# A change to a kernel

A Trainium2 kernel in Tile for eight cores. Each change is traced through the code before it is run; then its result is given, and at the end why.

## The inputs

From the reference program:

~~~python
D_MODEL = 1024
BATCH = 1
SEQ = 512
DEPTH = 2
CHUNK = 64
N_EVEN = (DEPTH + 1) // 2
N_ODD = DEPTH // 2
D_FF = 2816
DEEPNORM_ALPHA = (2 * DEPTH) ** 0.25
DEEPNORM_BETA = (8 * DEPTH) ** -0.25
LN_EPS = 1e-5
NEG_INF = -1e30
ATT_HEAD_DIM = 64
ATT_WIDTH = 3 * D_MODEL // 4
ATT_HEADS = ATT_WIDTH // ATT_HEAD_DIM
N_PREV_CHUNKS = 8
N_BAND = N_PREV_CHUNKS + 1
REL_CLIP = 128
SSM_WIDTH = D_MODEL - ATT_WIDTH
SSM_GROUP = 16
SSM_GROUPS = SSM_WIDTH // SSM_GROUP
SSM_STATE = 64
DT_MIN = 1e-3
DT_MAX = 1e-1
POOL_WINDOWS = (2, 4, 8, 16)
POOL_WIDTH = D_MODEL // 2
POOL_GROUP = POOL_WIDTH // len(POOL_WINDOWS)
SGU_WIDTH = D_MODEL - POOL_WIDTH
SGU_CHUNK = 128
SGU_HEADS = 4
SGU_HEAD_DIM = SGU_WIDTH // SGU_HEADS
AB_IN = 3 * ATT_WIDTH + SSM_WIDTH
CD_IN = POOL_WIDTH + 2 * SGU_WIDTH
kernel_name = 'hybrid_chunk_causal_encoder'
_first_inputs = setup_float32
_narrow_inputs = setup_float32
~~~

The reference program's inputs, by name, type and shape, before any split over the cores:

~~~text
x: bfloat16 [1, 512, 1024]
ln_g: bfloat16 [2, 3, 1024]
ln_b: bfloat16 [2, 3, 1024]
ffn_w_gate: bfloat16 [2, 2, 1024, 2816]
ffn_w_up: bfloat16 [2, 2, 1024, 2816]
ffn_w_down: bfloat16 [2, 2, 2816, 1024]
ab_w_in: bfloat16 [1, 1024, 2560]
ab_w_out: bfloat16 [1, 1024, 1024]
att_rel_bias: bfloat16 [1, 12, 257]
ssm_a_re: bfloat16 [1, 16, 64]
ssm_a_im: bfloat16 [1, 16, 64]
ssm_log_dt: bfloat16 [1, 16]
ssm_b_re: bfloat16 [1, 16, 64, 16]
ssm_b_im: bfloat16 [1, 16, 64, 16]
ssm_c_re: bfloat16 [1, 16, 16, 64]
ssm_c_im: bfloat16 [1, 16, 16, 64]
ssm_d: bfloat16 [1, 256]
ssm_w_glu: bfloat16 [1, 256, 256]
ssm_b_glu: bfloat16 [1, 256]
cd_w_in: bfloat16 [1, 1024, 1536]
cd_w_out: bfloat16 [1, 1024, 1024]
pool_w: bfloat16 [1, 4, 128, 128]
pool_scale: bfloat16 [1, 512]
sgu_ln_g: bfloat16 [1, 512]
sgu_ln_b: bfloat16 [1, 512]
sgu_w_s: bfloat16 [1, 4, 128, 128]
sgu_b_s: bfloat16 [1, 4, 128]
~~~

## The kernel

This version passes the check below. Parts that the changes do not touch are left out, as marked.

~~~python
import math
import ml_dtypes
import numpy as np
import concourse.bass as bass
import concourse.tile as tile
from concourse import mybir
BF = mybir.dt.bfloat16
F32 = mybir.dt.float32
I32 = mybir.dt.int32
A = mybir.AluOpType
AF = mybir.ActivationFunctionType
AX = mybir.AxisListType
GROUPS = [list(range(8))]
C8 = ("core_a", "core_b", "hbm")
C4 = ("core_a", "core_b")
ALPHA = 4.0 ** 0.25
EPS = 1e-5
MM = 0.135
GELU_C = 0.044715
MAGIC_RS = 1596981248.0
RS_C1 = -3.1110700464892465
RS_C0 = 4.351137150897514
RS_K = 0.44643571478281596
SYNC = mybir.DependencyInfo(mybir.DependencyClass.Sync, mybir.DependencyReason.DATA)
NEG = -1e30
TWO_PI = 2.0 * math.pi
MW = (128, 128, 96)
MO = (0, 128, 256)
# ... lines 29 to 50 left out
def _tables():
# ... lines 52 to 57 left out
    for g, w in enumerate((2, 4, 8, 16)):
# ... lines 59 to 65 left out
        band[g, :, 2] = (s - 128 > q - w).astype(np.float32)
    return c0.astype(bf), band.reshape(4 * 128, 384).astype(bf), inv
def kernel(tc: tile.TileContext, ins: dict, outs: list) -> None:
    nc = tc.nc
    V, S, G, PE, SY = nc.vector, nc.scalar, nc.gpsimd, nc.tensor, nc.sync
# ... lines 71 to 76 left out
    ext_d = nc.dram_tensor("rel_ext", [2, 384], BF)
    ext3_d = nc.dram_tensor("rel_ext3", [3, 384], BF)
    ins = {k: v[tuple(slice(None) for _ in v.shape)] for k, v in ins.items()}
    def bc(ap, shape):
        return ap.to_broadcast(shape)
    with (
        tc.sbuf_pool(name="wts", bufs=1) as wp,
        tc.sbuf_pool(name="work", bufs=2) as sp,
        tc.psum_pool(name="ps", bufs=8) as pp,
    ):
        uid = [0]
        def T(shape, dt=F32, tag=None, bufs=None):
            uid[0] += 1
            kw = {} if bufs is None else {"bufs": bufs}
            return sp.tile(shape, dt, name=f"{tag}_{uid[0]}", tag=tag, **kw)
        def W(shape, dt=BF, name=None):
            return wp.tile(shape, dt, name=name)
        def PS(shape, dt=F32):
            uid[0] += 1
            return pp.tile(shape, dt, name=f"ps_{uid[0]}", tag="ps")
        c0 = W([128, 384], name="c0")
        x_sb = T([128, 4, 1024], BF, "fall", 1)
        xv = ins["x"][0].rearrange("(b p) f -> p b f", p=128)
        wg, wu, wd = {}, {}, {}
        def gu_loads(l, j):
            i = 2 * l + j
            wg[i] = T([128, 8, 352], BF, "wg", 3)
            wu[i] = T([128, 8, 352], BF, "wu", 3)
            out = []
            for w, src in ((wg[i], ins["ffn_w_gate"]), (wu[i], ins["ffn_w_up"])):
                v = src[l, j].rearrange("(b p) f -> p b f", p=128)
                for s in range(2):
                    out.append(lambda w=w, v=v, s=s: SY.dma_start(out=w[:, 4 * s:4 * s + 4, :], in_=v[:, 4 * s:4 * s + 4, :]))
            return out
        def d_loads(l, j):
            i = 2 * l + j
            wd[i] = T([128, 3, 1024], BF, "wd", 3)
            src = ins["ffn_w_down"][l, j]
            w = wd[i]
            return [
                lambda: SY.dma_start(out=w[:, 0:2, :], in_=src[0:256].rearrange("(b p) f -> p b f", p=128)),
                lambda: SY.dma_start(out=w[0:96, 2, :], in_=src[256:352]),
            ]
        S.dma_start(out=c0[:], in_=c0_d[:, :])
        SY.dma_start(out=x_sb[:, 0:2, :], in_=xv[:, 0:2, :])
        for f in gu_loads(0, 0):
            f()
        SY.dma_start(out=x_sb[:, 2:4, :], in_=xv[:, 2:4, :])
        for f in d_loads(0, 0):
            f()
        lnr = W([96, 128], name="lnr")
        SY.dma_start(out=lnr[0:48, :], in_=ins["ln_g"].rearrange("l j (b p) -> (l j b) p", p=128))
        SY.dma_start(out=lnr[48:96, :], in_=ins["ln_b"].rearrange("l j (b p) -> (l j b) p", p=128))
        sa = W([128, 3], name="sa")
        G.dma_start(out=sa[:, 0:1], in_=ins["ssm_a_re"][0].rearrange("g (p o) -> (g p) o", o=1))
        G.dma_start(out=sa[:, 1:2], in_=ins["ssm_a_im"][0].rearrange("g (p o) -> (g p) o", o=1))
        for g in range(2):
            G.dma_start(out=sa[64 * g:64 * g + 64, 2:3], in_=ins["ssm_log_dt"][0:1, g:g + 1].to_broadcast([64, 1]))
        bcp = W([128, 2, 16], name="bcp")
        ccp = W([32, 2, 64], name="ccp")
        for n, (bk, ck) in enumerate((("ssm_b_re", "ssm_c_re"), ("ssm_b_im", "ssm_c_im"))):
            G.dma_start(out=bcp[:, n, :], in_=ins[bk][0].rearrange("g p h -> (g p) h"))
            G.dma_start(out=ccp[:, n, :], in_=ins[ck][0].rearrange("g h p -> (g h) p"))
        gmask = W([32, 2], name="gmask")
        G.dma_start(out=gmask[:], in_=gm_d[:, :])
        dcol = W([32, 2], name="dcol")
        G.dma_start(out=dcol[:, 0:1], in_=ins["ssm_d"].rearrange("o (p q) -> (o p) q", q=1))
        G.dma_start(out=dcol[:, 1:2], in_=ins["ssm_b_glu"].rearrange("o (p q) -> (o p) q", q=1))
        pid = nc.partition_id()
        grp = nc.s_assert_within(pid >> 1, 0, 3, skip_runtime_bounds_check_because="the core index is below 8")
        odd = nc.s_assert_within(pid - (grp << 1), 0, 1, skip_runtime_bounds_check_because="the core index is below 8")
        shr = nc.s_assert_within(grp * 3 + 1, 0, 10, skip_runtime_bounds_check_because="the core index is below 8")
        own = nc.s_assert_within(grp * 3 + odd * 2, 0, 11, skip_runtime_bounds_check_because="the core index is below 8")
        rel = ins["att_rel_bias"][0]
        g3 = nc.s_assert_within(grp * 3, 0, 9, skip_runtime_bounds_check_because="the core index is below 8")
        G.dma_start(out=ext3_d[:, 0:257], in_=rel[bass.ds(g3, 3), :])
        G.dma_start(out=ext3_d[:, 257:384], in_=rel[bass.ds(g3, 3), 256:257].to_broadcast([3, 127]))
        G.dma_start(out=ext_d[0:1, :], in_=ext3_d[1:2, :])
        G.dma_start(out=ext_d[1:2, :], in_=ext3_d[bass.ds(odd * 2, 1), :])
        wgl = W([32, 8, 32], name="wgl")
        G.dma_start(out=wgl[:], in_=ins["ssm_w_glu"][0].rearrange("(r p) f -> p r f", p=32))
        hk = W([128, 2, 2, 128], name="hk")
        for i in range(2):
            for dl in range(2):
                G.dma_start(
                    out=hk[:, i, dl, :],
                    in_=bass.AP(tensor=ext_d[:, :].tensor, offset=i * 384 + 1 + 128 * dl, ap=[[1, 128], [1, 128]]),
                )
        crow = W([1, 2, 128], name="crow")
        G.dma_start(out=crow[:], in_=ext_d[:, 256:384])
        abi = W([128, 8, 384], name="abi")
        av = ins["ab_w_in"][0].rearrange("(b p) f -> p b f", p=128)
        abo = W([128, 1024], name="abo")
        cdi = W([128, 8, 192], name="cdi")
        cv = ins["cd_w_in"][0].rearrange("(b p) f -> p b f", p=128)
        cdo_p = []
        cdo = W([128, 1024], name="cdo")
        plw = W([64, 128], name="plw")
        pls = W([128, 1], name="pls")
        band = W([128, 384], name="band")
        invc = W([64, 512], F32, name="invc")
        wsr = W([128, 128], name="wsr")
        bsr = W([1, 128], name="bsr")
        sgb = W([128, 2, 64], name="sgb")
        def ab_loads():
            out = []
            def ld(lo, n, src):
                out.append(lambda: SY.dma_start(out=abi[:, :, lo:lo + n], in_=av[:, :, bass.ds(src, n)]))
            ld(0, 32, pid * 32 + 2304)
            ld(32, 32, shr * 64 + odd * 32 + 1536)
            ld(64, 64, own * 64 + 1536)
            ld(128, 64, shr * 64)
            ld(192, 64, own * 64)
            ld(256, 64, shr * 64 + 768)
            ld(320, 64, own * 64 + 768)
            wo = ins["ab_w_out"][0]
            out.append(lambda: SY.dma_start(out=abo[0:32, :], in_=wo[bass.ds(pid * 32 + 768, 32), :]))
            out.append(lambda: SY.dma_start(out=abo[32:64, :], in_=wo[bass.ds(shr * 64 + odd * 32, 32), :]))
            out.append(lambda: SY.dma_start(out=abo[64:128, :], in_=wo[bass.ds(own * 64, 64), :]))
            return out
        def cd_loads():
            cdo_p.append(T([128, 1024], BF, "fall", 1))
            return [
                lambda: SY.dma_start(out=cdi[:, :, 0:64], in_=cv[:, :, bass.ds(pid * 64, 64)]),
                lambda: SY.dma_start(out=cdi[:, :, 64:128], in_=cv[:, :, bass.ds(pid * 64 + 1024, 64)]),
                lambda: SY.dma_start(out=cdi[:, :, 128:192], in_=cv[:, :, bass.ds(pid * 64 + 512, 64)]),
                lambda: SY.dma_start(out=wsr[:], in_=ins["sgu_w_s"][0, 0]),
                lambda: SY.dma_start(out=band[:], in_=band_d[bass.ds(grp * 128, 128), :]),
                lambda: SY.dma_start(out=plw[:], in_=ins["pool_w"][0, 0]),
                lambda: SY.dma_start(out=pls[:], in_=ins["pool_scale"].rearrange("o (p q) -> (o p) q", q=1)),
                lambda: SY.dma_start(out=invc[:], in_=inv_d[bass.ds(grp, 1), :].to_broadcast([64, 512])),
                lambda: SY.dma_start(out=bsr[:], in_=ins["sgu_b_s"][0]),
                lambda: SY.dma_start(out=sgb[:, 0, :], in_=ins["sgu_ln_g"].to_broadcast([128, 64])),
                lambda: SY.dma_start(out=sgb[:, 1, :], in_=ins["sgu_ln_b"].to_broadcast([128, 64])),
                lambda: SY.dma_start(out=cdo_p[0][:], in_=ins["cd_w_out"][0, bass.ds(grp * 128, 128), :]),
                lambda: SY.dma_start(out=cdo[64:128, :], in_=ins["cd_w_out"][0, bass.ds(pid * 64 + 512, 64), :]),
            ]
        queue = []
        mark = [None]
        def paced(n=1):
            for _ in range(min(n, len(queue))):
                for f in queue.pop(0):
                    tc.add_manual_dep(f().ins, mark[0].ins.name, SYNC, reason="load order")
        ident, onesm, jm = c0[:, 0:128], c0[:, 128:256], c0[:, 256:384]
        one1 = W([1, 256], name="one1")
        V.memset(one1[:], 1.0)
        ones64 = W([128, 64], name="ones64")
        V.memset(ones64[:], 1.0)
        hpi = W([128, 1], F32, name="hpi")
        V.memset(hpi[:], math.pi / 2)
        warm = W([128, 256], name="warm")
        V.memset(warm[:], 0.0)
        def keep_warm(n):
            pw = PS([64, 256])
            for _ in range(n):
                PE.matmul(pw[:], ones64[:], warm[:], start=True, stop=True)
        xT, y32, recv = {}, {}, {}
        def load_x(h):
            xT[h] = [T([128, 8, 4, 32], BF, f"xT{h}{q}", 1) for q in range(2)]
            for i in range(2):
                tb = 2 * h + i
                for q in range(2):
                    pt = PS([128, 4, 128], BF)
                    for b in range(4):
                        PE.transpose(pt[:, b, :], x_sb[:, tb, 128 * (4 * q + b):128 * (4 * q + b) + 128], ident)
                    dst = xT[h][q][:, 4 * i:4 * i + 4, :, :].rearrange("p r b t -> p b r t")
                    src = pt[:].rearrange("p b (r t) -> p b r t", r=4)
                    if q == 0:
                        V.tensor_copy(dst, src)
                    else:
                        S.copy(dst, src)
            y32[h] = T([128, 8, 32], F32, f"y32{h}")
            for q in range(2):
                G.tensor_copy(y32[h][:, 4 * q:4 * q + 4, :], xT[h][q][:, bass.ds(pid, 1), :, :].rearrange("p o b t -> p (o b) t"))
        lnT = W([128, 96], F32, name="lnT")
        def load_ln():
            lnp = PS([128, 96], BF)
            PE.transpose(lnp[:], lnr[:], ident[0:96, 0:96])
            V.tensor_scalar(out=lnT[:, 0:48], in0=lnp[:, 0:48], scalar1=RS_K, scalar2=None, op0=A.mult)
            V.tensor_copy(lnT[:, 48:96], lnp[:, 48:96])
        ring = []
        def exchange(stream, out_ap, in_ap, **pat):
            n = 1 if ring else 16
            ring.append(n)
            with tc.collective(replica_groups=GROUPS, shared_outs=[out_ap], sems=n, stream=stream) as cc:
                r = cc.sems[0]
                inc = cc.remote_dma_broadcast_einops(out_ap, in_ap, remote_sem=r, **pat)
                cc.wait_inc(r, inc, acquire=[out_ap])
        rank, after = {0: (2, 0, 0), 1: (2, 0, 1), 2: (0, 2)}, {}
        def project_out(h, pieces):
            part = [T([128, 8, 4, 32], BF, f"part{h}{c}", 1) for c in range(2)]
            recv[h] = [T([128, 8, 128], BF, f"recv{h}{c}", 1) for c in range(2)]
            n = len(pieces)
            pst = [PS([128, 2, 256]) for _ in range(4)]
            def mm(q, b, ks):
                for k in ks:
                    lw, rhs = pieces[k]
                    PE.matmul(pst[q][:, b, :], lw(2 * q + b), rhs, start=(k == 0), stop=(k == n - 1))
            if n > 1:
                for q in range(4):
                    mm(q, 0, range(n - 1))
                yield 4 * (n - 1) * MM, 0.0
            for c in range(2):
                for q in (2 * c, 2 * c + 1):
                    mm(q, 0, [n - 1])
                for q in (2 * c, 2 * c + 1):
                    mm(q, 1, range(n))
                    o = 2 * (q % 2)
                    dst = part[c][:, :, o:o + 2, :].rearrange("p s b t -> p b s t")
                    src = pst[q][:].rearrange("p b (s t) -> p b s t", s=8)
                    if q % 2 == 0:
                        S.copy(dst, src)
                    else:
                        V.tensor_copy(dst, src)
                exchange(f"p{h}{c}", recv[h][c][:], part[c][:].rearrange("p s b t -> p s (b t)"), rearrange="R p S f -> S p R f")
                if c == 1:
                    rank[h] = (0, h)
                yield (2 + 2 * n) * MM, 1.2 * c
        def rsqrt(var, shape, tag):
            yi = T(shape, I32, tag + "yi")
            V.tensor_scalar(out=yi[:], in0=var.bitcast(I32), scalar1=-0.5, scalar2=MAGIC_RS, op0=A.mult, op1=A.add)
            y = yi[:].bitcast(F32)
            t1 = T(shape, F32, tag + "t1")
            t2 = T(shape, F32, tag + "t2")
            t3 = T(shape, F32, tag + "t3")
            t4 = T(shape, F32, tag + "t4")
            V.tensor_tensor(t1[:], y, y, op=A.mult)
            V.tensor_tensor(t2[:], t1[:], var, op=A.mult)
            V.scalar_tensor_tensor(out=t3[:], in0=t2[:], scalar=RS_C1, in1=t2[:], op0=A.add, op1=A.mult)
            V.scalar_tensor_tensor(out=t4[:], in0=t3[:], scalar=RS_C0, in1=y, op0=A.add, op1=A.mult)
            return t4[:]
        def tail(h, idx, scale):
            final = idx == 5
# ... lines 310 to 313 left out
            for c in range(2):
# ... lines 315 to 317 left out
                V.scalar_tensor_tensor(
                    out=v[:, bs, :].rearrange("p b t -> p (b t)"), in0=acc[:, c, :], scalar=scale / ALPHA,
                    in1=y32[h][:, bs, :].rearrange("p b t -> p (b t)"), op0=A.mult, op1=A.add)
                S.activation(vv[:, bs, 1, :], v[:, bs, :], AF.Square)
                V.tensor_copy(vv[:, bs, 0, :], v[:, bs, :])
# ... lines 323 to 325 left out
            mean = T([128, 32], F32, "lnmean")
            S.copy(mean[:], st[:, 0:32])
            tm = T([128, 8, 32], F32, "lntm")
            G.tensor_tensor(tm[:], v[:], bc(mean[:].unsqueeze(1), [128, 8, 32]), op=A.subtract)
            tg = T([128, 8, 32], F32, "lntg")
            gcol = lnT[:, 8 * idx:8 * idx + 8]
            bcol = lnT[:, 48 + 8 * idx:56 + 8 * idx]
            G.tensor_tensor(tg[:], tm[:], bc(gcol.unsqueeze(2), [128, 8, 32]), op=A.mult)
            m2 = T([128, 32], F32, "lnm2")
            V.tensor_tensor(m2[:], mean[:], mean[:], op=A.mult)
            var = T([128, 32], F32, "lnvar")
            V.scalar_tensor_tensor(out=var[:], in0=st[:, 32:64], scalar=EPS / (ALPHA * ALPHA), in1=m2[:], op0=A.add, op1=A.subtract)
            yield 0.3, 0.8
            rs = rsqrt(var[:], [128, 32], "ln")
            yn = T([128, 8, 32], F32, "lnyn")
            yb = [T([128, 4, 32], BF, f"yb{h}{c}") for c in range(2)]
            if final:
                fin = T([32, 1024], BF, "fin", 1)
                fall = [T([32, 8, 512], BF, "wg", 3) for c in range(2)]
            else:
                xT[h] = [T([128, 8, 4, 32], BF, f"xT{h}{c}", 1) for c in range(2)]
            for c in range(2):
                bs = slice(4 * c, 4 * c + 4)
                V.tensor_tensor(yn[:, bs, :], tg[:, bs, :], bc(rs.unsqueeze(1), [128, 4, 32]), op=A.mult)
                V.tensor_tensor(yb[c][:], yn[:, bs, :], bc(bcol[:, bs].unsqueeze(2), [128, 4, 32]), op=A.add)
                if not final:
                    exchange(f"g{h}{c}", xT[h][c][:].rearrange("p r b t -> p r (b t)"), yb[c][:].rearrange("p b t -> p (b t)"), repeat="R p f -> S p R f")
            if final:
                yield 0.0, 1.4
                for c in range(2):
# ... lines 356 to 359 left out
                    if c == 0:
                        V.tensor_copy(fin[:, cs], pf[:].rearrange("p b d -> p (b d)"))
                    else:
                        S.copy(fin[:, cs], pf[:].rearrange("p b d -> p (b d)"))
                    exchange(f"g{h}{c}", fall[c][:], fin[:, cs], repeat="R p f -> S p R f")
                    SY.dma_start(out=of[256 * h:256 * h + 256, cs].rearrange("(r t) f -> t r f", t=32), in_=fall[c][:])
                return
            y32[h] = T([128, 8, 32], F32, f"y32{h}")
            G.tensor_tensor(y32[h][:], yn[:], bc(bcol.unsqueeze(2), [128, 8, 32]), op=A.add)
            rank[h] = after[h]
            yield 0.0, 4.0
        def xk(h, k):
            n = 8 // len(xT[h])
            return xT[h][k // n][:, :, k % n, :]
        def ffn(h, i):
            hid = T([128, 3, 256], BF, f"hid{h}", 1)
            for m in range(3):
                ps = [PS([128, 256]) for _ in range(2)]
                for u, w in enumerate((wg[i], wu[i])):
                    for k in range(8):
                        PE.matmul(ps[u][0:MW[m], :], w[:, k, MO[m]:MO[m] + MW[m]], xk(h, k), start=(k == 0), stop=(k == 7))
                    if u == 0:
                        sg = T([128, 256], F32, "sg")
                        mark[0] = S.activation(sg[0:MW[m]], ps[0][0:MW[m], :], AF.Silu)
                    else:
                        V.tensor_tensor(hid[0:MW[m], m, :], sg[0:MW[m]], ps[1][0:MW[m], :], op=A.mult)
                    yield 8 * MM, 0.0
            w = wd[i]
            pieces = [
                (lambda d, m=m: w[0:MW[m], m, 128 * d:128 * d + 128], hid[0:MW[m], m, :]) for m in range(3)
            ]
            yield from project_out(h, pieces)
        prep = {}
        def prepare_ssm():
            bbd = W([128, 2, 32], name="bbd")
            G.memset(bbd[:], 0.0)
            pa = W([128, 3], F32, name="pa")
            V.tensor_copy(pa[:], sa[:])
            cols = W([128, 40], F32, name="ssmcols")
            n = [0]
            def col():
                n[0] += 1
                return cols[:, n[0] - 1:n[0]]
            def tt(a, b, op):
                o = col()
                V.tensor_tensor(o, a, b, op=op)
                return o
            are, aim = pa[:, 0:1], pa[:, 1:2]
            dt = col()
            S.activation(dt, pa[:, 2:3], AF.Exp)
            e = tt(dt, are, A.mult)
            mag = col()
            S.activation(mag, e, AF.Exp)
            ang = tt(dt, aim, A.mult)
            MAGIC = 12582912.0
            TURN = 6.2831850
            HI = 6.28125
            MID = float(np.float32(TWO_PI - HI))
            LO = TWO_PI - HI - MID
            k0 = col()
            V.tensor_scalar(out=k0, in0=ang, scalar1=1.0 / TWO_PI, scalar2=MAGIC, op0=A.mult, op1=A.add)
            V.tensor_scalar(out=k0, in0=k0, scalar1=MAGIC, scalar2=None, op0=A.subtract)
            r0 = ang
            for cst in (HI, MID, LO):
                o = col()
                V.scalar_tensor_tensor(out=o, in0=k0, scalar=-cst, in1=r0, op0=A.mult, op1=A.add)
                r0 = o
            r0t = col()
            V.tensor_scalar(out=r0t, in0=r0, scalar1=1.0 / TWO_PI, scalar2=None, op0=A.mult)
            V.tensor_scalar(out=r0t, in0=r0t, scalar1=0.5, scalar2=-0.5, op0=A.min, op1=A.max)
            yield 0.0, 2.0
            def sincos(r, ab, so, co):
                S.activation(so, r, AF.Sin, scale=TURN)
                S.activation(ab, r, AF.Abs)
                S.activation(co, ab, AF.Sin, scale=-TURN, bias=hpi[:])
            sn, cs = col(), col()
            sincos(r0t, col(), sn, cs)
            abre = tt(mag, cs, A.mult)
            abim = tt(mag, sn, A.mult)
            nr = col()
            V.tensor_scalar(out=nr, in0=abre, scalar1=1.0, scalar2=None, op0=A.subtract)
            den = tt(tt(are, are, A.mult), tt(aim, aim, A.mult), A.add)
            rden = col()
            V.reciprocal(rden, den)
            cre = tt(tt(tt(nr, are, A.mult), tt(abim, aim, A.mult), A.add), rden, A.mult)
            cim = tt(tt(tt(abim, are, A.mult), tt(nr, aim, A.mult), A.subtract), rden, A.mult)
            yield 0.0, 2.0
            for n_, (s0, s1, op) in enumerate(((cre, cim, A.subtract), (cre, cim, A.add))):
                a0, a1 = (0, 1) if n_ == 0 else (1, 0)
                p0 = T([128, 16], F32, "bbp", 1)
                V.tensor_scalar(out=p0[:], in0=bcp[:, a1, :], scalar1=s1, scalar2=None, op0=A.mult)
                for g in range(2):
                    r = slice(64 * g, 64 * g + 64)
                    V.scalar_tensor_tensor(out=bbd[r, n_, 16 * g:16 * g + 16], in0=bcp[r, a0, :], scalar=s0[r], in1=p0[r], op0=A.mult, op1=op)
            bb = bbd
            cbd = T([32, 2, 2, 64], BF, "cbd", 1)
            V.tensor_tensor(
                cbd[:], bc(ccp[:].unsqueeze(2), [32, 2, 2, 64]),
                bc(gmask[:].unsqueeze(1).unsqueeze(3), [32, 2, 2, 64]), op=A.mult)
            pb = PS([32, 2, 128], BF)
            for n_ in range(2):
                PE.transpose(pb[:, n_, :], bb[:, n_, :], ident)
            bbT = W([32, 2, 128], name="bbT")
            V.tensor_copy(bbT[:], pb[:])
            pc = PS([128, 2, 32], BF)
            for n_ in range(2):
                PE.transpose(pc[:, n_, :], cbd[:, n_, :, :].rearrange("p g s -> p (g s)"), ident[0:32, 0:32])
            cT = W([128, 3, 32], name="cT")
            V.tensor_copy(cT[:, 0, :], pc[:, 0, :])
            V.tensor_scalar(out=cT[:, 1:3, :], in0=pc[:], scalar1=-1.0, scalar2=None, op0=A.mult)
            dg = W([32, 32], name="dg")
            dcf = W([32, 2], F32, name="dcf")
            V.tensor_copy(dcf[:], dcol[:])
            V.tensor_scalar(out=dg[:], in0=ident[0:32, 0:32], scalar1=dcf[:, 0:1], scalar2=None, op0=A.mult)
            hb = W([32, 1], F32, name="hb")
            V.tensor_scalar(out=hb[:], in0=dcf[:, 1:2], scalar1=0.5, scalar2=None, op0=A.mult)
            yield 0.0, 2.0
            tio = T([128, 512], F32, "pr", 1)
            G.iota(tio[:], pattern=[[1, 512]], base=0, channel_multiplier=0, allow_small_or_imprecise_dtypes=True)
            ph = T([128, 512], F32, "w0", 1)
            V.tensor_scalar(out=ph[:], in0=tio[:], scalar1=r0t, scalar2=None, op0=A.mult)
            kk = T([128, 512], F32, "w1", 1)
            V.tensor_scalar(out=kk[:], in0=ph[:], scalar1=MAGIC, scalar2=MAGIC, op0=A.add, op1=A.subtract)
            yield 0.0, 2.0
            r1 = T([128, 512], F32, "wr", 1)
            V.tensor_tensor(r1[:], ph[:], kk[:], op=A.subtract)
            sinT = W([128, 512], F32, name="sinT")
            cosT = W([128, 512], F32, name="cosT")
            sincos(r1[:], kk[:], sinT[:], cosT[:])
            magT = W([128, 256], F32, name="magT")
            S.activation(magT[:], tio[:, 0:256], AF.Identity, scale=0.0, bias=mag)
            prep.update(bbT=bbT, cT=cT, dg=dg, hb=hb, sinT=sinT, cosT=cosT, magT=magT)
            for i in range(2):
                V.memset(hk[0:64, i, 0, 0:64], NEG)
        def prepare_cd():
            pw = PS([128, 128], BF)
            PE.transpose(pw[:], wsr[:], ident)
            wt0 = T([128, 128], BF, "wt0", 1)
            V.tensor_copy(wt0[:], pw[:])
            wsT = W([128, 128], name="wsT")
            G.affine_select(out=wsT[:], in_=wt0[:], pattern=[[1, 128]], compare_op=A.is_ge, fill=0.0, base=0, channel_multiplier=-1)
            yield 0.1, 0.0
            pp_ = PS([128, 64], BF)
            PE.transpose(pp_[:], plw[:], ident[0:64, 0:64])
            plsf = W([128, 1], F32, name="plsf")
            V.tensor_copy(plsf[:], pls[:])
            plT = W([128, 64], name="plT")
            S.mul(plT[:], pp_[:], plsf[:])
            yield 0.1, 1.0
            for c in range(2):
                pc = PS([64, 512])
                PE.matmul(pc[:], plT[:], cdo_p[0][:, 512 * c:512 * c + 512], start=True, stop=True)
                S.copy(cdo[0:64, 512 * c:512 * c + 512], pc[:])
                yield 0.3, 1.0
            wsTk = W([128, 128], name="wsTk")
            S.mul(wsTk[:], wsT[:], RS_K * math.sqrt(512.0))
            prep.update(wsT=wsT, wsTk=wsTk)
# ... lines 517 to 519 left out
        def mixer_ab(h):
# ... lines 521 to 524 left out
            tr = T([128, 256], BF, "vtr")
            S.copy(tr[:], pv[:])
            uT = tr[0:32, :]
            yield 8 * MM, 0.0
# ... lines 529 to 534 left out
            for n_ in range(2):
                PE.matmul(pbu[:, n_, :], prep["bbT"][:, n_, :], uT, start=True, stop=True)
            c_, s_ = prep["cosT"][:, qs], prep["sinT"][:, qs]
            w0 = T([128, 2, 256], F32, "w0", 1)
            w1 = T([128, 2, 256], F32, "w1", 1)
            V.tensor_tensor(w1[:], pbu[:], bc(s_.unsqueeze(1), [128, 2, 256]), op=A.mult)
            V.tensor_tensor(w0[:], pbu[:], bc(c_.unsqueeze(1), [128, 2, 256]), op=A.mult)
            wr = T([128, 2, 256], F32, "wr", 1)
            G.tensor_tensor(wr[:, 0, :], w0[:, 0, :], w1[:, 1, :], op=A.add)
            V.tensor_tensor(wr[:, 1, :], w0[:, 1, :], w1[:, 0, :], op=A.subtract)
# ... lines 545 to 576 left out
            def norm(t, rsum):
                rinv = T([128, 1], F32, "rinv", 4)
                V.reciprocal(rinv[:], rsum[:])
                dgr[t] = T([128, 128], BF, "dgr", 4)
                S.mul(dgr[t][:], ident, rinv[:])
            def flip(t):
                b = 2 * h + tiles[t][0]
                pt = PS([128, 4, 128])
                for j in range(b + 1):
                    PE.matmul(pt[:, j, :], p[t][:, 128 * j:128 * j + 128], dgr[t][:], start=True, stop=True)
                pts[t] = T([128, 4, 128], BF, "pts", 2)
                if t % 2 == 0:
                    V.tensor_copy(pts[t][:, 0:b + 1, :], pt[:, 0:b + 1, :])
                else:
                    S.copy(pts[t][:, 0:b + 1, :], pt[:, 0:b + 1, :])
            def weigh(t):
                qb, i = tiles[t]
                b = 2 * h + qb
                rows = slice(64, 128) if i else slice(32, 64)
                cols = slice(32, 96) if i else slice(0, 32)
                for j in range(b + 1):
                    PE.matmul(po[rows, 128 * qb:128 * qb + 128], vT[:, j, cols], pts[t][:, j, :], start=(j == 0), stop=(j == b))
# ... lines 599 to 601 left out
            def scan(n):
                V.tensor_tensor_scan(
                    z[:, n, :], prep["magT"][:], wr[:, n, :],
                    0.0 if h == 0 else zprev[0][:, n, 255:256], A.mult, A.add)
# ... lines 606 to 659 left out
        def mixer_cd(h):
# ... lines 661 to 683 left out
            uT = T([128, 256], F32, "cu")
            mark[0] = S.activation(uT[64:128, :], pu[64:128, :], AF.Gelu_apprx_tanh)
            yield 10 * MM, 0.6
            yT = T([128, 256], BF, "yT")
            pp_ = PS([64, 256])
            for i in range(2):
                tb = 2 * h + i
                o = pp_[:, 128 * i:128 * i + 128]
                PE.matmul(o, xcb[:, tb, :], band[:, 0:128] if tb == 0 else band[:, 128:256], start=True, stop=(tb == 0))
                if tb:
                    PE.matmul(o, xcb[:, tb - 1, :], band[:, 256:384], start=False, stop=True)
            V.tensor_tensor(yT[0:64, :], pp_[:], invc[:, qs], op=A.mult)
            psv = PS([128, 256])
# ... lines 697 to 701 left out
            sm = T([128, 4], F32, "csm")
            V.tensor_reduce(out=sm[:], in_=sall[:].rearrange("p r f -> p f r"), axis=AX.X, op=A.add)
            mu = T([128, 2], F32, "cmu")
            V.tensor_scalar(out=mu[:], in0=sm[:, 0:2], scalar1=1.0 / 512, scalar2=None, op0=A.mult)
            m2 = T([128, 2], F32, "cm2")
            V.scalar_tensor_tensor(out=m2[:], in0=mu[:], scalar=-512.0, in1=mu[:], op0=A.mult, op1=A.mult)
            var = T([128, 2], F32, "cvar")
            V.scalar_tensor_tensor(out=var[:], in0=sm[:, 2:4], scalar=512.0 * EPS, in1=m2[:], op0=A.add, op1=A.add)
            rs = rsqrt(var[:], [128, 2], "c")
            vm = T([128, 2, 64], BF, "cvm")
            wr = T([128, 2, 128], BF, "cwr")
            for i in range(2):
                V.scalar_tensor_tensor(out=vm[:, i, :], in0=v[:, i, :], scalar=mu[:, i:i + 1], in1=sgb[:, 0, :], op0=A.subtract, op1=A.mult)
            for i in range(2):
                S.mul(wr[:, i, :], prep["wsTk"][:], rs[:, i:i + 1])
            yield 0.0, 2.8
            for i in range(2):
                PE.matmul(psv[64:128, 128 * i:128 * i + 128], vm[:, i, :], wr[:, i, :], start=False, stop=(i == 1))
            V.tensor_tensor(yT[64:128, :], uT[64:128, :], psv[64:128, :], op=A.mult)
            yield 0.2, 0.8
            yield from project_out(h, [(lambda d: cdo[:, 128 * d:128 * d + 128], yT[:])])
        of = outs[0][0]
        stages = [
            lambda h: ffn(h, 0), mixer_ab, lambda h: ffn(h, 1),
            lambda h: ffn(h, 2), mixer_cd, lambda h: ffn(h, 3),
        ]
        def half(h):
            load_x(h)
            yield 1.5, 0.5
            if h == 0:
                yield 0.0, 0.0
            for n, stage in enumerate(stages):
                yield from stage(h)
                nxt = n + 1
                after[h] = (1, h) if nxt in (1, 4) else (2, nxt, h)
                yield from tail(h, n, 1.0 if n in (1, 4) else 0.5)
        def preparation():
            yield from prepare_ssm()
            load_ln()
            yield 0.1, 50.0
            while len(loads) > 2 or queue:
                yield 0.0, 2.0
            yield from prepare_cd()
        loads = [(10.0, ab_loads, 4), (20.0, lambda: gu_loads(0, 1), 1), (28.0, lambda: d_loads(0, 1), 2),
                 (36.0, lambda: gu_loads(1, 0), 1), (46.0, lambda: d_loads(1, 0), 2), (52.0, cd_loads, 4),
                 (75.0, lambda: gu_loads(1, 1), 1), (85.0, lambda: d_loads(1, 1), 2)]
        chains = [[3.8, half(0), 0], [10.0, half(1), 1], [8.5, preparation(), 2]]
        E = mybir.EngineType
        with tc.manual_schedule(engines={E.PE, E.DVE, E.Activation, E.SP}):
            keep_warm(14)
            clock = due = 0.0
            while chains:
                now = max(clock, min(c[0] for c in chains)) + 0.1
                c = min((c for c in chains if c[0] <= now), key=lambda c: rank[c[2]])
                if c[0] > clock + 0.4:
                    keep_warm(min(24, int((c[0] - clock) * 0.6 / MM)))
                clock = max(clock, c[0])
                try:
                    p, l = next(c[1])
                    clock += p
                    c[0] = clock + l
                except StopIteration:
                    chains.remove(c)
                while loads and loads[0][0] <= clock:
                    fs, size = loads[0][1](), loads.pop(0)[2]
                    queue += [fs[i:i + size] for i in range(0, len(fs), size)]
                if clock > due:
                    paced(1)
                    due = clock + 2.4
~~~

## The check

Each version is built for the chip and then run in the instruction-level simulator with its race detector on. The run must end, and the outputs must be finite and agree with the reference within bounds. A version can fail by a data race, a semaphore race, a deadlock, NaN or inf, wrong values, a read of memory that it has not written, or a refusal by the build. The simulator fills memory that was never written with NaN and refuses most reads of bytes that still belong to an earlier tile. Tile gives a tile its slot at its first write; tiles of one tag take their slots in the order in which the code first writes them, while other ready work may be reordered; a deadlock over slots is found when the kernel is built.

## Change 1, to the kernel above

~~~diff
--- before.py
+++ after.py
@@ -105,8 +105,9 @@
             out = []
             for w, src in ((wg[i], ins["ffn_w_gate"]), (wu[i], ins["ffn_w_up"])):
                 v = src[l, j].rearrange("(b p) f -> p b f", p=128)
-                for s in range(2):
-                    out.append(lambda w=w, v=v, s=s: SY.dma_start(out=w[:, 4 * s:4 * s + 4, :], in_=v[:, 4 * s:4 * s + 4, :]))
+                n = 4 if i == 0 else 2
+                for s in range(0, 8, n):
+                    out.append(lambda w=w, v=v, s=s: SY.dma_start(out=w[:, s:s + n, :], in_=v[:, s:s + n, :]))
             return out
         def d_loads(l, j):
             i = 2 * l + j
@@ -114,24 +115,25 @@
             src = ins["ffn_w_down"][l, j]
             w = wd[i]
             return [
-                lambda: SY.dma_start(out=w[:, 0:2, :], in_=src[0:256].rearrange("(b p) f -> p b f", p=128)),
+                lambda: SY.dma_start(out=w[:, 0, :], in_=src[0:128]),
+                lambda: SY.dma_start(out=w[:, 1, :], in_=src[128:256]),
                 lambda: SY.dma_start(out=w[0:96, 2, :], in_=src[256:352]),
             ]
         S.dma_start(out=c0[:], in_=c0_d[:, :])
+        sa = W([128, 3], name="sa")
+        S.dma_start(out=sa[:, 0:1], in_=ins["ssm_a_re"][0].rearrange("g (p o) -> (g p) o", o=1))
+        S.dma_start(out=sa[:, 1:2], in_=ins["ssm_a_im"][0].rearrange("g (p o) -> (g p) o", o=1))
+        for g in range(2):
+            S.dma_start(out=sa[64 * g:64 * g + 64, 2:3], in_=ins["ssm_log_dt"][0:1, g:g + 1].to_broadcast([64, 1]))
         SY.dma_start(out=x_sb[:, 0:2, :], in_=xv[:, 0:2, :])
         for f in gu_loads(0, 0):
             f()
-        SY.dma_start(out=x_sb[:, 2:4, :], in_=xv[:, 2:4, :])
         for f in d_loads(0, 0):
             f()
+        SY.dma_start(out=x_sb[:, 2:4, :], in_=xv[:, 2:4, :])
         lnr = W([96, 128], name="lnr")
         SY.dma_start(out=lnr[0:48, :], in_=ins["ln_g"].rearrange("l j (b p) -> (l j b) p", p=128))
         SY.dma_start(out=lnr[48:96, :], in_=ins["ln_b"].rearrange("l j (b p) -> (l j b) p", p=128))
-        sa = W([128, 3], name="sa")
-        G.dma_start(out=sa[:, 0:1], in_=ins["ssm_a_re"][0].rearrange("g (p o) -> (g p) o", o=1))
-        G.dma_start(out=sa[:, 1:2], in_=ins["ssm_a_im"][0].rearrange("g (p o) -> (g p) o", o=1))
-        for g in range(2):
-            G.dma_start(out=sa[64 * g:64 * g + 64, 2:3], in_=ins["ssm_log_dt"][0:1, g:g + 1].to_broadcast([64, 1]))
         bcp = W([128, 2, 16], name="bcp")
         ccp = W([32, 2, 64], name="ccp")
         for n, (bk, ck) in enumerate((("ssm_b_re", "ssm_c_re"), ("ssm_b_im", "ssm_c_im"))):
@@ -169,7 +171,7 @@
         abo = W([128, 1024], name="abo")
         cdi = W([128, 8, 192], name="cdi")
         cv = ins["cd_w_in"][0].rearrange("(b p) f -> p b f", p=128)
-        cdo_p = []
+        cdo_p, cd_in = [], []
         cdo = W([128, 1024], name="cdo")
         plw = W([64, 128], name="plw")
         pls = W([128, 1], name="pls")
@@ -196,6 +198,9 @@
             return out
         def cd_loads():
             cdo_p.append(T([128, 1024], BF, "fall", 1))
+            def last():
+                cd_in.append(True)
+                return SY.dma_start(out=cdo[64:128, :], in_=ins["cd_w_out"][0, bass.ds(pid * 64 + 512, 64), :])
             return [
                 lambda: SY.dma_start(out=cdi[:, :, 0:64], in_=cv[:, :, bass.ds(pid * 64, 64)]),
                 lambda: SY.dma_start(out=cdi[:, :, 64:128], in_=cv[:, :, bass.ds(pid * 64 + 1024, 64)]),
@@ -209,14 +214,18 @@
                 lambda: SY.dma_start(out=sgb[:, 0, :], in_=ins["sgu_ln_g"].to_broadcast([128, 64])),
                 lambda: SY.dma_start(out=sgb[:, 1, :], in_=ins["sgu_ln_b"].to_broadcast([128, 64])),
                 lambda: SY.dma_start(out=cdo_p[0][:], in_=ins["cd_w_out"][0, bass.ds(grp * 128, 128), :]),
-                lambda: SY.dma_start(out=cdo[64:128, :], in_=ins["cd_w_out"][0, bass.ds(pid * 64 + 512, 64), :]),
+                last,
             ]
         queue = []
-        mark = [None]
+        mark = [None, None]
         def paced(n=1):
             for _ in range(min(n, len(queue))):
+                last = mark[1]
                 for f in queue.pop(0):
-                    tc.add_manual_dep(f().ins, mark[0].ins.name, SYNC, reason="load order")
+                    mark[1] = f()
+                    tc.add_manual_dep(mark[1].ins, mark[0].ins.name, SYNC, reason="load order")
+                    if last is not None:
+                        tc.add_manual_dep(mark[1].ins, last.ins.name, SYNC, reason="one load at a time")
         ident, onesm, jm = c0[:, 0:128], c0[:, 128:256], c0[:, 256:384]
         one1 = W([1, 256], name="one1")
         V.memset(one1[:], 1.0)
@@ -245,9 +254,10 @@
                         V.tensor_copy(dst, src)
                     else:
                         S.copy(dst, src)
+        def own_tokens(h):
             y32[h] = T([128, 8, 32], F32, f"y32{h}")
             for q in range(2):
-                G.tensor_copy(y32[h][:, 4 * q:4 * q + 4, :], xT[h][q][:, bass.ds(pid, 1), :, :].rearrange("p o b t -> p (o b) t"))
+                S.copy(y32[h][:, 4 * q:4 * q + 4, :], xT[h][q][:, bass.ds(pid, 1), :, :].rearrange("p o b t -> p (o b) t"))
         lnT = W([128, 96], F32, name="lnT")
         def load_ln():
             lnp = PS([128, 96], BF)
@@ -262,7 +272,7 @@
                 r = cc.sems[0]
                 inc = cc.remote_dma_broadcast_einops(out_ap, in_ap, remote_sem=r, **pat)
                 cc.wait_inc(r, inc, acquire=[out_ap])
-        rank, after = {0: (2, 0, 0), 1: (2, 0, 1), 2: (0, 2)}, {}
+        rank, after = {0: (0, 0), 1: (0, 1), 2: (0, 2)}, {}
         def project_out(h, pieces):
             part = [T([128, 8, 4, 32], BF, f"part{h}{c}", 1) for c in range(2)]
             recv[h] = [T([128, 8, 128], BF, f"recv{h}{c}", 1) for c in range(2)]
@@ -335,8 +345,9 @@
             V.tensor_tensor(m2[:], mean[:], mean[:], op=A.mult)
             var = T([128, 32], F32, "lnvar")
             V.scalar_tensor_tensor(out=var[:], in0=st[:, 32:64], scalar=EPS / (ALPHA * ALPHA), in1=m2[:], op0=A.add, op1=A.subtract)
-            yield 0.3, 0.8
+            yield 0.3, 0.9
             rs = rsqrt(var[:], [128, 32], "ln")
+            yield 0.0, 1.2
             yn = T([128, 8, 32], F32, "lnyn")
             yb = [T([128, 4, 32], BF, f"yb{h}{c}") for c in range(2)]
             if final:
@@ -385,6 +396,8 @@
                         V.tensor_tensor(hid[0:MW[m], m, :], sg[0:MW[m]], ps[1][0:MW[m], :], op=A.mult)
                     yield 8 * MM, 0.0
             w = wd[i]
+            if i == 0:
+                own_tokens(h)
             pieces = [
                 (lambda d, m=m: w[0:MW[m], m, 128 * d:128 * d + 128], hid[0:MW[m], m, :]) for m in range(3)
             ]
@@ -427,13 +440,27 @@
             r0t = col()
             V.tensor_scalar(out=r0t, in0=r0, scalar1=1.0 / TWO_PI, scalar2=None, op0=A.mult)
             V.tensor_scalar(out=r0t, in0=r0t, scalar1=0.5, scalar2=-0.5, op0=A.min, op1=A.max)
-            yield 0.0, 2.0
+            yield 0.0, 1.5
             def sincos(r, ab, so, co):
                 S.activation(so, r, AF.Sin, scale=TURN)
                 S.activation(ab, r, AF.Abs)
                 S.activation(co, ab, AF.Sin, scale=-TURN, bias=hpi[:])
             sn, cs = col(), col()
             sincos(r0t, col(), sn, cs)
+            tio = T([128, 512], F32, "pr", 1)
+            G.iota(tio[:], pattern=[[1, 512]], base=0, channel_multiplier=0, allow_small_or_imprecise_dtypes=True)
+            ph = T([128, 512], F32, "w0", 1)
+            V.tensor_scalar(out=ph[:], in0=tio[:], scalar1=r0t, scalar2=None, op0=A.mult)
+            kk = T([128, 512], F32, "w1", 1)
+            V.tensor_scalar(out=kk[:], in0=ph[:], scalar1=MAGIC, scalar2=MAGIC, op0=A.add, op1=A.subtract)
+            r1 = T([128, 512], F32, "wr", 1)
+            V.tensor_tensor(r1[:], ph[:], kk[:], op=A.subtract)
+            sinT = W([128, 512], F32, name="sinT")
+            cosT = W([128, 512], F32, name="cosT")
+            sincos(r1[:], kk[:], sinT[:], cosT[:])
+            magT = W([128, 256], F32, name="magT")
+            S.activation(magT[:], tio[:, 0:256], AF.Identity, scale=0.0, bias=mag)
+            yield 0.0, 2.0
             abre = tt(mag, cs, A.mult)
             abim = tt(mag, sn, A.mult)
             nr = col()
@@ -443,7 +470,8 @@
             V.reciprocal(rden, den)
             cre = tt(tt(tt(nr, are, A.mult), tt(abim, aim, A.mult), A.add), rden, A.mult)
             cim = tt(tt(tt(abim, are, A.mult), tt(nr, aim, A.mult), A.subtract), rden, A.mult)
-            yield 0.0, 2.0
+            yield 0.0, 3.5
+            load_ln()
             for n_, (s0, s1, op) in enumerate(((cre, cim, A.subtract), (cre, cim, A.add))):
                 a0, a1 = (0, 1) if n_ == 0 else (1, 0)
                 p0 = T([128, 16], F32, "bbp", 1)
@@ -456,6 +484,7 @@
             V.tensor_tensor(
                 cbd[:], bc(ccp[:].unsqueeze(2), [32, 2, 2, 64]),
                 bc(gmask[:].unsqueeze(1).unsqueeze(3), [32, 2, 2, 64]), op=A.mult)
+            yield 0.0, 4.5
             pb = PS([32, 2, 128], BF)
             for n_ in range(2):
                 PE.transpose(pb[:, n_, :], bb[:, n_, :], ident)
@@ -473,21 +502,6 @@
             V.tensor_scalar(out=dg[:], in0=ident[0:32, 0:32], scalar1=dcf[:, 0:1], scalar2=None, op0=A.mult)
             hb = W([32, 1], F32, name="hb")
             V.tensor_scalar(out=hb[:], in0=dcf[:, 1:2], scalar1=0.5, scalar2=None, op0=A.mult)
-            yield 0.0, 2.0
-            tio = T([128, 512], F32, "pr", 1)
-            G.iota(tio[:], pattern=[[1, 512]], base=0, channel_multiplier=0, allow_small_or_imprecise_dtypes=True)
-            ph = T([128, 512], F32, "w0", 1)
-            V.tensor_scalar(out=ph[:], in0=tio[:], scalar1=r0t, scalar2=None, op0=A.mult)
-            kk = T([128, 512], F32, "w1", 1)
-            V.tensor_scalar(out=kk[:], in0=ph[:], scalar1=MAGIC, scalar2=MAGIC, op0=A.add, op1=A.subtract)
-            yield 0.0, 2.0
-            r1 = T([128, 512], F32, "wr", 1)
-            V.tensor_tensor(r1[:], ph[:], kk[:], op=A.subtract)
-            sinT = W([128, 512], F32, name="sinT")
-            cosT = W([128, 512], F32, name="cosT")
-            sincos(r1[:], kk[:], sinT[:], cosT[:])
-            magT = W([128, 256], F32, name="magT")
-            S.activation(magT[:], tio[:, 0:256], AF.Identity, scale=0.0, bias=mag)
             prep.update(bbT=bbT, cT=cT, dg=dg, hb=hb, sinT=sinT, cosT=cosT, magT=magT)
             for i in range(2):
                 V.memset(hk[0:64, i, 0, 0:64], NEG)
@@ -727,9 +741,8 @@
         ]
         def half(h):
             load_x(h)
-            yield 1.5, 0.5
-            if h == 0:
-                yield 0.0, 0.0
+            rank[h] = (2, 0, h)
+            yield 1.1, 0.5
             for n, stage in enumerate(stages):
                 yield from stage(h)
                 nxt = n + 1
@@ -737,19 +750,18 @@
                 yield from tail(h, n, 1.0 if n in (1, 4) else 0.5)
         def preparation():
             yield from prepare_ssm()
-            load_ln()
             yield 0.1, 50.0
-            while len(loads) > 2 or queue:
+            while not cd_in:
                 yield 0.0, 2.0
             yield from prepare_cd()
-        loads = [(10.0, ab_loads, 4), (20.0, lambda: gu_loads(0, 1), 1), (28.0, lambda: d_loads(0, 1), 2),
-                 (36.0, lambda: gu_loads(1, 0), 1), (46.0, lambda: d_loads(1, 0), 2), (52.0, cd_loads, 4),
-                 (75.0, lambda: gu_loads(1, 1), 1), (85.0, lambda: d_loads(1, 1), 2)]
-        chains = [[3.8, half(0), 0], [10.0, half(1), 1], [8.5, preparation(), 2]]
+        loads = [(10.0, ab_loads, 4), (20.0, lambda: gu_loads(0, 1), 1), (20.0, lambda: d_loads(0, 1), 1),
+                 (44.0, lambda: gu_loads(1, 0), 1), (44.0, lambda: d_loads(1, 0), 1), (60.0, cd_loads, 4),
+                 (75.0, lambda: gu_loads(1, 1), 1), (85.0, lambda: d_loads(1, 1), 1)]
+        chains = [[3.9, half(0), 0], [13.0, half(1), 1], [4.5, preparation(), 2]]
         E = mybir.EngineType
         with tc.manual_schedule(engines={E.PE, E.DVE, E.Activation, E.SP}):
-            keep_warm(14)
-            clock = due = 0.0
+            keep_warm(12)
+            clock, due = 3.9, 0.0
             while chains:
                 now = max(clock, min(c[0] for c in chains)) + 0.1
                 c = min((c for c in chains if c[0] <= now), key=lambda c: rank[c[2]])
~~~

### Trace

1. Hunks in order.
- `gu_loads`: pieces of 4 blocks for i = 0, else of 2; tags "wg", "wu", bufs 3.
- `d_loads`: three single-block pieces.
- `sa` DMAs move from G to S; `x_sb[:, 2:4]` goes after `d_loads(0, 0)`.
- `cd_in` list and `last()` replace the final cd lambda.
- `paced`: second dependency through `mark[1]`.
- `own_tokens` split from `load_x`; ScalarE replaces GpSimd; tag `y32{h}`.
- `rank` starts at (0, ·).
- `tail`: one yield longer, one added.
- `ffn`: calls `own_tokens` when i == 0.
- `prepare_ssm`: iota and sine block moves up, `load_ln` moves in, yields change.
- `half`, `preparation`, `loads`, `chains`: new times and conditions.

2. `gu_loads` closure. The lambda binds `w`, `v`, `s`, but `n` is free. Does a late call see another `n`? `n` is a local of one call and depends only on `i`, which is fixed there, so both loop trips set the same value. For i = 0, s = 0, 4 with n = 4. For i = 1, s = 0, 2, 4, 6 with n = 2, so blocks 0 to 7 are covered, in 8 lambdas. `d_loads` covers rows 0:128, 128:256 and 256:352 into blocks 0, 1 and 96 rows of 2. These are the rows that `MW` and `MO` read. Closed.

3. Opening DMAs. `c0`, then four `sa` DMAs on S write columns 0, 1 and both halves of column 2. `V.tensor_copy(pa[:], sa[:])` is still the first reader, later in the trace. No cast is involved (BF to BF, as the same DMAs had), so the Trainium skill's cast restriction to GpSimd does not arise. `x_sb[:, 2:4]` is read only by `load_x(1)`, emitted later.

4. `paced`. First trip: `last = mark[1]` is None, so only the `mark[0]` edge is added. Is `mark[0]` set? With the clock at 3.9, `half(0)` runs `load_x` and reaches 5.0. At 5.0 `prepare_ssm` takes its first step. At 5.5 `ffn` sets `mark[0]`. `ab_loads` needs clock 10, so it is set. In later groups, each member depends on the last member of the group before. `f()` returns the DMA object, and the `last()` function also returns it. All edges point from an earlier SP instruction to a later one, or from an earlier Activation one to a later SP one, so no cycle arises from these edges.

5. `own_tokens`. Who writes `y32[h]` before `tail(h, 0)` reads it? `ffn(h, 0)` has i == 0 and calls it before `project_out`; `tail` follows. `xT[h]` is still the tile of `load_x`: the next tile of that tag is made in `tail`, later in the trace, and its slot waits for the copy. Operands: SBUF bf16 in, SBUF fp32 out, on ScalarE, legal. The offset `bass.ds(pid, 1)` now serves an Activation instruction. `pid` served SP and GpSimd before; no printed line ties it to one engine. Low residual risk.

6. Moved sine block. It needs `r0t`, `mag`, `hpi` and `MAGIC`, all assigned above the new place. `sincos(r1[:], kk[:], ...)` overwrites `kk` after `r1` has been formed from it; Tile orders that. "w0", "w1", "wr" and "pr" get their first tile from preparation, before any `mixer_ab`. The column count is unchanged.

7. `load_ln` before the first `lnT` read. The loop by hand: preparation steps at 5.0 (next 6.5), at 6.58 (next 8.58), at 8.74 (next 12.24). `half(0)` reaches 11.98 after six ffn steps, then 13.06 after the first `project_out` yield. `half(1)` with rank (0, 1) runs `load_x(1)`, to 14.16. Preparation then emits `load_ln`. `project_out` finishes at 16.32 and `tail(0, 0)` starts near 17.5, so `lnT` is written first. The last part of `prepare_ssm` comes due near 18.7, ahead of `mixer_ab(0)`, since the printed `tail` yields alone add 6.4 after 17.5.

8. PSUM at 14.16: `pst` holds 4 of 8 slots, and `load_x(1)` took 4 whose copies are already emitted. `load_ln` needs one more. Its transpose precedes the closing matmuls of `pst` on TensorE. Could it wait for them? Slots come from a free pool, and the `load_x` tiles free through V and S copies that need nothing later. No cycle.

9. Are the paced pieces emitted before their readers? Groups: ab 3, gu 8 plus d 3, gu 8 plus d 3, cd 4, gu 8 plus d 3. At most one goes per 2.4 of clock, and in dense ffn steps of 1.08 about one per 3.2. ab goes near 10.9, 14.2 and 17. From 20, eleven groups end near 48 to 52; `ffn(0, 1)` follows `mixer_ab` and a tail, plausibly 45 to 52, needing `wu` by its second step (group 8, near 40 to 43) and `wd` about 8 later.

10. The second batch: `wu[2]` completes near group 19, about 65 to 74. `ffn(0, 2)` comes about 20 after the start of `ffn(0, 1)`, so about 65 to 72. If the reader came first, it would read blocks not yet written. The margin depends on `mixer_ab` and `tail`, which are partly left out, so the printed lines do not decide it. The replacement of `while len(loads) > 2 or queue` by `while not cd_in` fits a backlog past clock 75 and still holds `prepare_cd` until `cdo_p[0]`, `wsr`, `plw` and `pls` are all emitted.

11. `prepare_cd` against `mixer_cd(0)`: the cd groups end near 80 to 95, while stage 4 starts near 85 to 92. Its opening lines are left out, so whether it waits cannot be seen. The tile `cdo_p` shares tag "fall" with `x_sb`, whose readers end with `load_x(1)` at 14, so the slot is free.

12. Slot order for "wg": `wg[3]` waits for `wg[0]`, whose last reader is `ffn(1, 0)`, near 27, well before the load. The final `fall` tiles come after. No slot cycle.

13. Weighing. Structure, operands, closures and dependencies close. The riskiest new access is the TensorE read of `wu[2]` in `ffn(0, 2)` (or the first read in `mixer_cd`) against loads now cut into more paced groups; what closes it, if it closes, is `(44.0, lambda: gu_loads(1, 0), 1)` with `due = clock + 2.4`. An early read there would be the first fault, a read of unwritten memory. No printed line makes it certain, so the forecast is a pass with that reservation.

Verdict before the run: it passes the check (chance of passing: 66 in 100).

### Result

The version passed the check.

## Why change 1 passed

A near version read memory that it had not written, or went out of bounds:

~~~text
concourse.bass_interp.WorkerFailure: Worker process crashed during simulation: 1 (exit code 1), 2 (exit code 1), 3 (exit code 1), 4 (exit code 1), 5 (exit code 1), 6 (exit code 1), 7 (exit code 1), 8 (exit code 1)
Worker 1 raised RuntimeError: Attempt to read data for sbuf tensor lnT_175 (id: 35) accessed memory that's uninitialized
(The other workers' errors are in this exception's `raised`, and on stderr.)
~~~

From that version to this one (the hunks that bear on the fault; 8 others are left out):

~~~diff
--- before.py
+++ after.py
@@ -263,5 +273,5 @@
                 inc = cc.remote_dma_broadcast_einops(out_ap, in_ap, remote_sem=r, **pat)
                 cc.wait_inc(r, inc, acquire=[out_ap])
-        rank, after = {0: (2, 0, 0), 1: (2, 0, 1), 2: (0, 2)}, {}
+        rank, after = {0: (0, 0), 1: (0, 1), 2: (0, 2)}, {}
         def project_out(h, pieces):
             part = [T([128, 8, 4, 32], BF, f"part{h}{c}", 1) for c in range(2)]
@@ -429,5 +441,5 @@
             V.tensor_scalar(out=r0t, in0=r0, scalar1=1.0 / TWO_PI, scalar2=None, op0=A.mult)
             V.tensor_scalar(out=r0t, in0=r0t, scalar1=0.5, scalar2=-0.5, op0=A.min, op1=A.max)
-            yield 0.0, 2.0
+            yield 0.0, 1.5
             def sincos(r, ab, so, co):
                 S.activation(so, r, AF.Sin, scale=TURN)
@@ -449,5 +461,5 @@
             magT = W([128, 256], F32, name="magT")
             S.activation(magT[:], tio[:, 0:256], AF.Identity, scale=0.0, bias=mag)
-            yield 0.0, 1.0
+            yield 0.0, 2.0
             abre = tt(mag, cs, A.mult)
             abim = tt(mag, sn, A.mult)
@@ -459,5 +471,6 @@
             cre = tt(tt(tt(nr, are, A.mult), tt(abim, aim, A.mult), A.add), rden, A.mult)
             cim = tt(tt(tt(abim, are, A.mult), tt(nr, aim, A.mult), A.subtract), rden, A.mult)
-            yield 0.0, 1.5
+            yield 0.0, 3.5
+            load_ln()
             for n_, (s0, s1, op) in enumerate(((cre, cim, A.subtract), (cre, cim, A.add))):
                 a0, a1 = (0, 1) if n_ == 0 else (1, 0)
@@ -472,5 +485,5 @@
                 cbd[:], bc(ccp[:].unsqueeze(2), [32, 2, 2, 64]),
                 bc(gmask[:].unsqueeze(1).unsqueeze(3), [32, 2, 2, 64]), op=A.mult)
-            yield 0.0, 2.5
+            yield 0.0, 4.5
             pb = PS([32, 2, 128], BF)
             for n_ in range(2):
@@ -729,7 +742,6 @@
         def half(h):
             load_x(h)
-            yield 1.5, 0.5
-            if h == 0:
-                yield 0.0, 0.0
+            rank[h] = (2, 0, h)
+            yield 1.1, 0.5
             for n, stage in enumerate(stages):
                 yield from stage(h)
@@ -739,13 +751,12 @@
         def preparation():
             yield from prepare_ssm()
-            load_ln()
             yield 0.1, 50.0
-            while len(loads) > 2 or queue:
+            while not cd_in:
                 yield 0.0, 2.0
             yield from prepare_cd()
-        loads = [(10.0, ab_loads, 4), (20.0, lambda: gu_loads(0, 1), 1), (28.0, lambda: d_loads(0, 1), 2),
-                 (36.0, lambda: gu_loads(1, 0), 1), (46.0, lambda: d_loads(1, 0), 2), (52.0, cd_loads, 4),
-                 (75.0, lambda: gu_loads(1, 1), 1), (85.0, lambda: d_loads(1, 1), 2)]
-        chains = [[3.9, half(0), 0], [13.2, half(1), 1], [12.0, preparation(), 2]]
+        loads = [(10.0, ab_loads, 4), (20.0, lambda: gu_loads(0, 1), 1), (20.0, lambda: d_loads(0, 1), 1),
+                 (44.0, lambda: gu_loads(1, 0), 1), (44.0, lambda: d_loads(1, 0), 1), (60.0, cd_loads, 4),
+                 (75.0, lambda: gu_loads(1, 1), 1), (85.0, lambda: d_loads(1, 1), 1)]
+        chains = [[3.9, half(0), 0], [13.0, half(1), 1], [4.5, preparation(), 2]]
         E = mybir.EngineType
         with tc.manual_schedule(engines={E.PE, E.DVE, E.Activation, E.SP}):
~~~

The schedule at the end decides emission order: the generator with the lowest rank among those due runs next. Tile orders a read behind a write only if the write was emitted first. The tile that the near version's message names is `lnT`: `load_ln()` writes it, and `tail` takes `gcol` and `bcol` from it.

In this version `load_ln()` follows `yield 0.0, 3.5` inside `prepare_ssm`, and preparation starts at 4.5. By hand its steps fall at clock 5.0, 6.58 and 8.74; the fourth, which emits `load_ln()`, comes at 14.16, right after `load_x(1)`. `tail(0, 0)` becomes due at 17.52 and is picked at 18.48. The write is emitted first.

In the near version preparation starts at 12.0 and `load_ln()` comes only after all of `prepare_ssm`, four waits later (2.0, 1.0, 1.5 and 2.5, together 7.0). Its first three steps come at 12.38, 14.54 and 15.62. At 17.12 `half(0)`, then ranked (0, 0), beats preparation, ranked (0, 2), so `tail(0, 0)` starts while `load_ln()` is at least 2.5 away. The message names `lnT_175` as uninitialized, which fits; that the reader is the `gcol` product is likely, as the message names no instruction. The rule comes from the code's order and the message.

On a chip. No chip run of this version is shown, and a pass in the simulator leaves that open.

The trace in hindsight. The forecast was right. Step 7 decided it: its hand schedule puts `load_ln` at 14.16, ahead of the first `lnT` read. One number there is false: "`tail(0, 0)` starts near 17.5". 17.52 is when it is due; at 17.40 the limit is 17.50, so `half(1)` takes another step and the tail starts at 18.48. The conclusion stands, with more margin.

Step 13 named `wu[2]` as the riskiest read; the near run shows `lnT`. Steps 9 to 11 rest on left-out parts of `mixer_ab`, `tail` and `mixer_cd` and on estimated times. The pass settles their doubt for this schedule: no early read of a paced load was reported. It also settles step 5's doubt over `bass.ds(pid, 1)` on ScalarE.

To carry over. When start times, ranks or yields of interleaved generators change, walk the picker by hand and check that each shared tile's writer, here `load_ln()`, is emitted before the first reader in another generator.
